# A change to a kernel

A Trainium2 kernel in Tile. Each change is traced through the code before it is run; then its result is given, and at the end why.

## The inputs

From the reference program:

~~~python
D_MODEL = 1024
BATCH = 1
SEQ = 1024
DEPTH = 1
EPS = 1e-6
HG_HEADS = 8
HG_DK = 128
HG_DV = D_MODEL // HG_HEADS
HG_KW = HG_HEADS * HG_DK
HG_VW = HG_HEADS * HG_DV
HG_CHUNK = 32
CONV_WIDTH = D_MODEL
CONV_K = 31
IN_SIZES = (HG_KW, HG_KW, HG_VW, HG_VW, CONV_WIDTH, CONV_WIDTH, D_MODEL, D_MODEL)
IN_SPLITS = tuple(int(s) for s in np.cumsum(IN_SIZES)[:-1])
N_IN = sum(IN_SIZES)
PEER_HEADS = 8
PEER_NKEYS = 128
PEER_EXPERTS = PEER_NKEYS * PEER_NKEYS
PEER_DQ = 256
PEER_TOPK = 16
PEER_BLOCK = 128
kernel_name = 'hybrid_hgrn2_conformer_peer_adaln'
_drawn_inputs = setup_inputs
def setup_inputs(seed: int = 0) -> dict:
    key = jax.random.key(seed)
    ks = jax.random.split(key, 24)
    L = DEPTH
    def nrm(k, shape, scale):
        return jax.random.normal(k, shape, jnp.float32) * scale
    return {
        'x': nrm(ks[0], (BATCH, SEQ, D_MODEL), 1.0),
        'c': nrm(ks[1], (BATCH, D_MODEL), 1.0),
        'ada_w': nrm(ks[2], (L, D_MODEL, 6 * D_MODEL), 0.5 * D_MODEL ** -0.5),
        'ada_b': nrm(ks[3], (L, 6 * D_MODEL), 0.02),
        'norm1_g': 1.0 + nrm(ks[4], (L, D_MODEL), 0.02),
        'w_in': nrm(ks[5], (L, D_MODEL, N_IN), D_MODEL ** -0.5),
        'lb_logits': nrm(ks[6], (L + 1, HG_KW), 0.5),
        'hg_norm_g': 1.0 + nrm(ks[7], (L, HG_VW), 0.02),
        'w_a': nrm(ks[8], (L, HG_VW, D_MODEL), HG_VW ** -0.5),
        'conv_w': nrm(ks[9], (L, CONV_K, CONV_WIDTH), CONV_K ** -0.5),
        'conv_b': nrm(ks[10], (L, CONV_WIDTH), 0.02),
        'conv_ln_g': 1.0 + nrm(ks[11], (L, CONV_WIDTH), 0.02),
        'conv_ln_b': nrm(ks[12], (L, CONV_WIDTH), 0.02),
        'w_b': nrm(ks[13], (L, CONV_WIDTH, D_MODEL), CONV_WIDTH ** -0.5),
        'w_out': nrm(ks[14], (L, D_MODEL, D_MODEL), D_MODEL ** -0.5),
        'norm2_g': 1.0 + nrm(ks[15], (L, D_MODEL), 0.02),
        'peer_wq': nrm(ks[16], (L, D_MODEL, PEER_HEADS * PEER_DQ), D_MODEL ** -0.5),
        'peer_keys': nrm(ks[17], (L, PEER_HEADS, 2, PEER_NKEYS, PEER_DQ // 2), (PEER_DQ // 2) ** -0.5),
        'peer_u': nrm(ks[18], (L, PEER_EXPERTS, D_MODEL), D_MODEL ** -0.5),
        'peer_v': nrm(ks[19], (L, PEER_EXPERTS, D_MODEL), PEER_HEADS ** -0.5),
        'final_g': 1.0 + nrm(ks[20], (D_MODEL,), 0.02),
    }
def setup_inputs(seed=0):
    import zlib
    import numpy as np
    out = dict(_drawn_inputs(seed))
    spreads = {}
    factors = {'ada_b': 3.433,
     'norm1_g': 8.0,
     'hg_norm_g': 22.152,
     'conv_b': 64.0,
     'conv_ln_g': 64.0,
     'conv_ln_b': 64.0,
     'norm2_g': 52.561,
     'final_g': 8.098}
    for name, (base, spread) in spreads.items():
        noise = np.random.default_rng([zlib.crc32(name.encode()), seed]).standard_normal(out[name].shape)
        drawn = base * np.exp(spread * noise) if base else spread * noise
        out[name] = jnp.asarray(drawn.astype(out[name].dtype))
    for name, factor in factors.items():
        out[name] = (out[name] * factor).astype(out[name].dtype)
    return out
~~~

## The kernel

This version passes the check below. Parts that the changes do not touch are left out, as marked.

~~~python
from collections import deque
from contextlib import ExitStack
import numpy as np
import concourse.bass as bass
from concourse import mybir
F32 = mybir.dt.float32
F32R = mybir.dt.float32r
BF16 = mybir.dt.bfloat16
I32 = mybir.dt.int32
U32 = mybir.dt.uint32
AF = mybir.ActivationFunctionType
OP = mybir.AluOpType
AX = mybir.AxisListType
PSUM = bass.MemoryType.PSUM
P = 128
S = 1024
D = 1024
KB = D // P
EPS = 1e-6
TAPS = 31
HALO = TAPS - 1
HEADS = 8
TOPK = 16
NKEYS = 128
T = 512
NB = T // P
CHUNKS = S // T
PASSES = [([0, 1, 2], 3), ([4, 5, 6], 2)]
WIDE = 3
DENSE = [b for bs, nu in PASSES for b in bs[:nu]]
MIXED = [b for bs, nu in PASSES for b in bs[nu:]]
GATHERED = [3, 7]
IGRP = 8
TG = 16
LAG = 2
AHEAD = 2
RATE_PICK = 0.6
RATE_GATHER = 0.2
HASTE = 1.05
LATER = 300
SOONER = 300
REC_BUFS = 2
NORM_RATE = 0.5
NORM_AT = 1
REC_RATE = 2.5
GL_BUFS = 4
BEATS = 2
GAT_BUFS = 3
GAT_MORE = 3
VRAW = 3
TAP_RATE = 0.9
ADA_RATE = 0.15
ROWS = [TOPK // (a + 1) for a in range(TOPK)]
NCAND = sum(ROWS)
LEVELS = [64, 32, 16, 8, 4, 2]
NEG = -3.0e38
LBMIN = 2.0 ** -63
SEL = 4
def bcast_row(ap, n):
    return bass.AP(tensor=ap.tensor, offset=ap.offset, ap=[[0, P], [1, n]])
class Side:
    def __init__(self):
        self.jobs = []
    def start(self, gen, rate):
        self.jobs.append([gen, rate, 0.0, 0])
        return self.jobs[-1]
    def tick(self, tc=None, later=0):
        if tc:
            tc.cur_priority += later
        for job in list(self.jobs):
            job[2] += job[1]
            while job[2] >= 1:
                job[2] -= 1
                job[3] += 1
                if next(job[0], self) is self:
                    self.jobs.remove(job)
                    break
        if tc:
            tc.cur_priority -= later
    def drain(self, n=None):
        while self.jobs and n != 0:
            for _ in self.jobs.pop(0)[0]:
                pass
            n = n and n - 1
    def until(self, ready):
        while not ready():
            for job in list(self.jobs):
                next(job[0], None)
def layer_kernel(tc, a, out):
    def tile_pool(name, bufs, **kw):
        return tc.tile_pool(name=name, bufs=bufs, reuse_waits="tile", **kw)
    nc = tc.nc
    side, rec, norm = Side(), Side(), Side()
    taps, due = deque(), [0.0]
    def work_taps(n):
        while n and taps:
            f, *args = taps.popleft()
            f(*args)
            n -= 1
    beats, seen = deque(maxlen=BEATS), [0]
    def tick():
        code = nc.cur_bb.bb.instructions
        n = len(code)
        for i in range(n - 1, seen[0] - 1, -1):
            if code[i].engine == mybir.EngineType.DVE:
                beats.append(code[i].name)
                break
        side.tick(tc, LATER)
        if len(beats) == BEATS:
            for ins in code[n:]:
                if ins.engine == mybir.EngineType.DVE:
                    tc.add_manual_dep(ins, beats[0], mybir.DependencyInfo(
                        mybir.DependencyClass.NoSync, mybir.DependencyReason.DATA), reason="pace")
        rec.tick(tc, -SOONER)
        norm.tick(tc, -SOONER)
        due[0] = min(due[0] + TAP_RATE, 2.0)
        work_taps(int(due[0]))
        due[0] -= int(due[0])
        seen[0] = len(code)
    ctx = ExitStack()
    with ctx:
        def pool(name, bufs, space=None, right=False):
            kw = {"space": space} if space else {}
            if right:
                kw["side"] = "right"
            return ctx.enter_context(tile_pool(name=name, bufs=bufs, **kw))
        const = pool("const", 1)
        dram = pool("dram", 1, bass.MemoryType.DRAM)
        small = pool("small", 2)
        ctx_gps = ctx.enter_context(ExitStack())
        spare = [ctx_gps.enter_context(tile_pool(name="gps", bufs=1, space=PSUM, side="right"))]
        turn = [0, 0]
        def bank():
            turn[0] += 1
            return spare[turn[0] % len(spare)].tile([P, 4, P], F32, name="gps")
        def cload(name, shape, dt=F32, where=const):
            t = where.tile(shape, dt, name=name)
            nc.sync.dma_start(t, a[name])
            return t
# ... lines 140 to 145 left out
        lmask = const.tile([P, len(LEVELS) + 1, 64], mybir.dt.int8, name="lmask8")
        with tile_pool(name="mask", bufs=1) as mp:
            nc.vector.tensor_copy(lmask, cload("lmask", [P, len(LEVELS) + 1, 64], I32, mp))
        meanw = const.tile([P, P], F32, name="meanw")
        nc.vector.memset(meanw, 1.0 / D)
        state = const.tile([P, HEADS, P], F32, name="state")
        nc.vector.memset(state, 0.0)
        def rstd_of(ssq, n, scale, tag):
            m = small.tile([P, n], F32, name=tag + "m")
            nc.vector.tensor_scalar(m, ssq, scale, EPS, op0=OP.mult, op1=OP.add)
            t = small.tile([P, n], F32, name=tag + "t")
            r = small.tile([P, n], F32, name=tag + "r")
# ... lines 158 to 166 left out
        lb = const.tile([P, KB], F32, name="lb")
        lbc = const.tile([P, KB], F32, name="lbc")
        lmx = small.tile([P, KB], F32, name="lmx")
        le = small.tile([P, 2, KB], F32, name="le")
# ... lines 171 to 179 left out
        rows = dram.tile([8, D], F32, name="rows")
        SH1, A1, G1, SH2, A2, G2 = range(6)
        def ada(js, cols=None):
            with tile_pool(name="ada", bufs=2, side="right") as ap_:
                cT = cload("cT", [P, KB], where=ap_)
                cs = ap_.tile([P, KB], F32, name="cs", bufs=1)
                nc.scalar.activation(cs, cT, AF.Sigmoid)
                nc.vector.tensor_mul(cs, cs, cT)
                csb = ap_.tile([P, KB, P], F32, name="csb", bufs=1)
                nc.vector.tensor_copy(csb, cs[:, :, None].to_broadcast([P, KB, P]))
                for j in js:
                    v, hf = divmod(j, 2)
                    hs = slice(512 * hf, 512 * hf + 512)
                    b = ap_.tile([P, 512], F32, name="adab")
                    nc.sync.dma_start(b, bcast_row(a["ada_b"][512 * j:512 * j + 512], 512))
                    if v in (A1, A2):
                        g = ap_.tile([P, 512], F32, name="adag")
                        nc.sync.dma_start(g, bcast_row(a["norm1_g" if v == A1 else "norm2_g"][hs], 512))
                    ps = bank().rearrange("p x i -> p (x i)")
                    for kh in range(2):
                        w = ap_.tile([P, 4, 512], F32, name="adaw", bufs=3 if cols else 2)
                        nc.sync.dma_start(w, a["ada_w"][j][:, 4 * kh:4 * kh + 4])
                        for k in range(4):
                            nc.tensor.matmul(ps, csb[:, 4 * kh + k], w[:, k], start=kh + k == 0, stop=kh + k == 4)
                        yield
                    r = ap_.tile([P, 512], F32, name="adar")
                    nc.vector.tensor_add(r, ps, b)
                    if v in (A1, A2):
                        nc.vector.scalar_tensor_tensor(r, r, 1.0, g, op0=OP.add, op1=OP.mult)
                    if cols:
                        ps = bank()
                        for x in range(4):
                            nc.tensor.transpose(ps[:, x], r[:, P * x:P * x + P], ident)
                        nc.vector.tensor_copy(cols[v][:, 4 * hf:4 * hf + 4], ps[:, :, 0])
                    else:
                        nc.sync.dma_start(rows[v:v + 1, hs], r[0:1])
        def row(where, i, name, bufs=1):
            t = where.tile([P, D], F32, name=name, bufs=bufs)
            nc.sync.dma_start(t, bcast_row(rows[i], D))
            return t
        def split(hi, lo, src):
            nc.scalar.activation(hi, src, AF.Copy)
            nc.vector.tensor_sub(lo, src, hi.bitcast(F32))
        def transpose_split(pp, src, hi, lo, b):
            for k0 in range(0, KB, 4):
                ps = pp.tile([P, 4, P], F32, name="hps")
                for k in range(4):
                    nc.tensor.transpose(ps[:, k], src[:, P * (k0 + k):P * (k0 + k + 1)], ident)
                d = (slice(None), slice(k0, k0 + 4), slice(P * b, P * b + P))
                split(hi[d], lo[d], ps)
        h1d = dram.tile([S, D], F32, name="h1d")
        u2d = dram.tile([S, D], F32, name="u2d")
        mbd = dram.tile([P, KB, S], F32, name="mbd")
        sgd = dram.tile([P, KB, S], F32, name="sgd")
        cvd = dram.tile([P, KB, S], F32, name="cvd")
        ogd = dram.tile([P, KB, S], F32, name="ogd")
        u2s = dram.tile([len(PASSES), 2, P, KB, P * WIDE], F32, name="u2s")
        wd = dram.tile([S // TG, P, NKEYS, TG], F32, name="wd")
        GQ, GF, GI, GG, GCA, GCB, GGA, GGB = range(8)
        class Mm:
            def __init__(self, mc, plan):
                self.wp = mc.enter_context(tile_pool(name="wp", bufs=4))
                self.acc = mc.enter_context(tile_pool(name="acc", bufs=3, space=PSUM))
                self.hps = mc.enter_context(tile_pool(name="hps", bufs=3, space=PSUM))
                spare.append(mc.enter_context(tile_pool(name="gpx", bufs=1, space=PSUM)))
                mc.callback(spare.pop)
                self.plan = deque(plan)
                self.ready = deque()
                self.ahead = False
            def prepare(self):
                if self.plan:
# ... lines 251 to 253 left out
                    for k in range(2):
                        raw = self.wp.tile([P, 4, 256], F32, name="raw", bufs=2)
                        nc.sync.dma_start(raw, a[name][i][:, 4 * k:4 * k + 4])
                        hi = self.wp.tile([P, 4, 256], F32R, name="whi")
                        lo = self.wp.tile([P, 4, 256], F32R, name="wlo")
                        split(hi, lo, raw)
                        r.append((hi, lo))
                    self.ready.append((name, i, r))
                    tc.cur_priority += SOONER
            def weights(self, name, i):
                if not self.ready:
                    self.prepare()
                n, j, r = self.ready.popleft()
                assert (n, j) == (name, i)
                self.ahead = not self.ready
                return r
            def mm3(self, ps, l, r, step):
                for k in range(KB):
                    nc.tensor.matmul(ps, l(0, k), r(0, k), start=k == 0, stop=False)
                    nc.tensor.matmul(ps, l(0, k), r(1, k), start=False, stop=False)
                    nc.tensor.matmul(ps, l(1, k), r(0, k), start=False, stop=k == KB - 1)
                    if k % step == step - 1:
                        tick()
                if self.ahead:
                    self.ahead = False
                    self.prepare()
            def feat(self, w, m, act):
                s = slice(P * m, P * m + P)
                ps = self.acc.tile([P, T], F32, name="acc")
                self.mm3(ps, lambda i, k: w[k // 4][i][:, k % 4, s],
                         lambda i, k: act[i][k] if isinstance(act[i], list) else act[i][:, k], 2)
                return ps
            def tok(self, ws, bs, act):
                ps = self.acc.tile([P, 2, 256], F32, name="acc")
                for x, (w, b) in enumerate(zip(ws, bs)):
                    s = slice(P * b, P * b + P)
                    self.mm3(ps[:, x], lambda i, k: act[i][:, k, s], lambda i, k: w[k // 4][i][:, k % 4], 4)
                return ps
        def normed(M, where, raw):
            for b in range(S // P):
                xt = where.tile([P, D], F32, name="xt", bufs=2)
                nc.sync.dma_start(xt, a["x"][P * b:P * b + P])
                xn = where.tile([P, D], F32, name="xn", bufs=2)
                ssq = small.tile([P, 1], F32, name="ssq")
# ... lines 298 to 300 left out
                for k0 in range(0, KB, 4):
                    ps = M.hps.tile([P, 4, P], F32, name="hps")
# ... lines 303 to 305 left out
        def modulate(raw, u, cols):
            for c in range(CHUNKS):
                for k in range(KB):
                    t = raw[:, k, T * c:T * c + T]
                    nc.vector.tensor_scalar(t, t, cols[A1][:, k:k + 1], cols[SH1][:, k:k + 1],
                                            op0=OP.mult, op1=OP.add)
                    split(u[c][0][:, k], u[c][1][:, k], t)
        def gate(M, where, u, sec, g, dst):
            wg = M.weights("w_in", 4 * sec + g)
            sg = where.tile([P, 2, S], F32, name="sgo")
            for m in range(2):
                for c in range(CHUNKS):
                    nc.scalar.activation(sg[:, m, T * c:T * c + T], M.feat(wg, m, u[c]), AF.Sigmoid)
            nc.sync.dma_start(dst[:, 2 * g:2 * g + 2], sg)
        def conv_in(M, cp, u, g):
            wb = M.weights("w_in", 4 * GCB + g)
            sg = cp.tile([P, 2, S], F32, name="sg")
            for m in range(2):
                for c in range(CHUNKS):
                    nc.scalar.activation(sg[:, m, T * c:T * c + T], M.feat(wb, m, u[c]), AF.Sigmoid)
            wa = M.weights("w_in", 4 * GCA + g)
            for m in range(2):
                while len(taps) > TAPS * (GL_BUFS - 1):
                    work_taps(1)
                gl = cp.tile([P, HALO + S], F32, name="gl", bufs=GL_BUFS)
                nc.gpsimd.memset(gl[:, :HALO], 0.0)
                for c in range(CHUNKS):
                    ts = slice(T * c, T * c + T)
                    nc.vector.tensor_mul(gl[:, HALO + T * c:HALO + T * c + T], M.feat(wa, m, u[c]), sg[:, m, ts])
                ys = []
                for j in range(TAPS):
                    taps.append((tap, cp, gl, ys, 2 * g + m, j))
        def tap(cp, gl, ys, cb, j):
            if j == 0:
                ys.append(cp.tile([P, S], F32, name="y", bufs=2))
                nc.vector.tensor_scalar(ys[0], gl[:, :S], convw[:, cb, 0:1], vecs[:, 0, cb:cb + 1],
                                        op0=OP.mult, op1=OP.add)
            else:
                nc.vector.scalar_tensor_tensor(ys[0], gl[:, j:j + S], convw[:, cb, j:j + 1], ys[0],
                                               op0=OP.mult, op1=OP.add)
            if j == TAPS - 1:
                nc.sync.dma_start(cvd[:, cb], ys[0])
        def conv_norm(M, cp, c, ch):
            cv = []
            for k in range(KB):
                cv.append(cp.tile([P, T], F32, name="cv", bufs=KB + 1))
                nc.sync.dma_start(cv[k], cvd[:, k, T * c:T * c + T])
            ch += [], []
            yield
            ps = M.hps.tile([P, T], F32, name="hps")
            for k in range(KB):
                nc.tensor.matmul(ps, meanw, cv[k], start=k == 0, stop=k == KB - 1)
            mean = cp.tile([P, T], F32, name="mean")
            nc.scalar.activation(mean, ps, AF.Copy)
            yield
            ps = M.hps.tile([P, T], F32, name="hps")
            for k in range(KB):
                nc.vector.tensor_sub(cv[k], cv[k], mean)
                sq = cp.tile([P, T], F32, name="sq", bufs=2)
                nc.scalar.activation(sq, cv[k], AF.Square)
                nc.tensor.matmul(ps, meanw, sq, start=k == 0, stop=k == KB - 1)
                yield
            vv = cp.tile([P, T], F32, name="sq", bufs=2)
            nc.vector.tensor_scalar(vv, ps, EPS, None, op0=OP.add)
            rs = mean
            nc.scalar.activation(rs, vv, AF.Ln)
            nc.scalar.activation(rs, rs, AF.Exp, scale=-0.5)
            yield
            nc.vector.tensor_mul(vv, vv, rs)
            nc.vector.tensor_mul(vv, vv, rs)
            nc.vector.tensor_scalar(vv, vv, -0.5, 1.5, op0=OP.mult, op1=OP.add)
            nc.vector.tensor_mul(rs, rs, vv)
            for k in range(KB):
                y = cv[k]
                nc.vector.scalar_tensor_tensor(y, y, vecs[:, 1, k:k + 1], rs, op0=OP.mult, op1=OP.mult)
                sq = cp.tile([P, T], F32, name="sq", bufs=2)
                nc.scalar.activation(sq, y, AF.Sigmoid, bias=vecs[:, 2, k:k + 1])
                nc.vector.scalar_tensor_tensor(y, y, vecs[:, 2, k:k + 1], sq, op0=OP.add, op1=OP.mult)
                ch[0].append(cp.tile([P, T], F32R, name=f"chi{k}"))
                ch[1].append(cp.tile([P, T], F32R, name="cv", bufs=KB + 1))
                split(ch[0][k], ch[1][k], y)
                yield
        def conv_out(M, cp, c, ch):
            for g in range(4):
                wy = M.weights("w_b", g)
                for m in range(2):
                    d = mbd[:, 2 * g + m, T * c:T * c + T]
                    sg = cp.tile([P, T], F32, name="sgb")
                    nc.sync.dma_start(sg, d)
                    nc.vector.tensor_mul(sg, M.feat(wy, m, ch), sg)
                    nc.sync.dma_start(d, sg)
        def merge(M, where, c, mg):
            ts = slice(T * c, T * c + T)
            with tile_pool(name="mgt", bufs=2) as mt:
                og = ([mt.tile([P, T], F32R, name=f"oghi{k}", bufs=1) for k in range(KB)], [])
                raw = [mt.tile([P, T], F32, name="oglo", bufs=KB + 1) for _ in range(KB)]
                for k in range(KB):
                    nc.sync.dma_start(raw[k], ogd[:, k, ts])
                for k in range(KB):
                    og[1].append(mt.tile([P, T], F32R, name="oglo", bufs=KB + 1))
                    split(og[0][k], og[1][k], raw[k])
                for g in range(4):
                    wy = M.weights("w_a", g)
                    for m in range(2):
                        k = 2 * g + m
                        sg = mt.tile([P, T], F32, name="sg2")
                        nc.sync.dma_start(sg, sgd[:, k, ts])
                        mb = mt.tile([P, T], F32, name="mb")
# ... lines 414 to 417 left out
        def out_norm(M, c, mg, u2):
            with tile_pool(name="on", bufs=2) as mt:
                grow, arow, shrow = (row(mt, v, f"row{v}") for v in (G1, A2, SH2))
                h = mt.tile([P, NB, D], F32, name="h", bufs=1)
                ssq = [small.tile([P, 2], F32, name=f"ssq{b}") for b in range(NB)]
                last = None
                def turn(b, un):
                    transpose_split(M.hps, un, u2[0], u2[1], b)
                    gb = NB * c + b
                    for n, (blocks, nu) in enumerate(PASSES):
                        if gb in blocks[:nu]:
                            o = P * blocks.index(gb)
                            for x in range(2):
                                nc.sync.dma_start(u2s[n, x, :, :, o:o + P],
                                                  u2[x][:, :, P * b:P * b + P].bitcast(F32))
                for p in range(2):
                    ws = [M.weights("w_out", 2 * p), M.weights("w_out", 2 * p + 1)]
                    cs = slice(512 * p, 512 * p + 512)
                    for b in range(NB):
                        r = slice(T * c + P * b, T * c + P * b + P)
                        xt = mt.tile([P, 512], F32, name="xr")
# ... lines 439 to 456 left out
        def project(M, hp, g, u):
            q = hp.tile([P, 2, T], F32, name="q", bufs=2)
            w = M.weights("w_in", 4 * GQ + g)
            for m in range(2):
                nc.scalar.activation(q[:, m], M.feat(w, m, u), AF.Copy)
            f = hp.tile([P, 2, T], F32, name="f", bufs=2)
            w = M.weights("w_in", 4 * GF + g)
            for m in range(2):
                nc.scalar.activation(f[:, m], M.feat(w, m, u), AF.Sigmoid)
                h = 2 * g + m
                nc.vector.tensor_scalar(f[:, m], f[:, m], lbc[:, h:h + 1], lb[:, h:h + 1], op0=OP.mult, op1=OP.add)
            v = hp.tile([P, NB, 256], F32, name="v", bufs=2)
            w = M.weights("w_in", 4 * GI + g)
            for b in range(0, NB, 2):
                nc.scalar.activation(v[:, b:b + 2], M.tok((w, w), (b, b + 1), u), AF.Copy)
            zg = hp.tile([P, NB, 256], F32, name="zg", bufs=2)
            w = M.weights("w_in", 4 * GG + g)
            for b in range(0, NB, 2):
                ps = M.tok((w, w), (b, b + 1), u)
                nc.scalar.activation(zg[:, b:b + 2], ps, AF.Sigmoid)
                nc.vector.tensor_mul(zg[:, b:b + 2], ps, zg[:, b:b + 2])
            return q, f, v, zg
        def recurs(M, hp, c, u, between):
            scanm = hp.tile([P, P], F32, name="scanm")
            nc.vector.memset(scanm, 1.0)
            for g in range(4):
                z = project(M, hp, g, u)
                rec.drain()
                rec.start(recur(M, hp, g, c, z, scanm), REC_RATE)
                between(g)
        def recur(M, hp, g, c, z, scanm):
            q, f, v, zg = z
            shape = [P, 2, T]
            bc = hp.tile(shape, F32, name="bc")
            e = hp.tile(shape, F32, name="e", bufs=REC_BUFS)
            k = hp.tile(shape, F32, name="k")
# ... lines 493 to 499 left out
            sc = hp.tile([P, 2, NB, P], F32, name="sc")
            def ch(t, m, b):
                return t[:, m, P * b:P * b + P]
            for m in range(2):
                ps = M.hps.tile([P, NB, P], F32, name="hps")
                for b in range(NB):
                    nc.tensor.matmul(ps[:, b], ch(k, m, b), ch(q, m, b), start=True, stop=True)
                yield
                nc.vector.tensor_mul(sc[:, m], ps, ident[:, None, :].to_broadcast([P, NB, P]))
            for li, h in reversed(list(enumerate(LEVELS + [1]))):
                e = hp.tile(shape, F32, name="e", bufs=REC_BUFS)
                qk = hp.tile(shape, F32, name="qk", bufs=REC_BUFS)
# ... lines 512 to 529 left out
                ps = M.hps.tile([P, 2, NB, 64], F32, name="hps")
# ... lines 531 to 542 left out
            e = hp.tile(shape, F32, name="e", bufs=REC_BUFS)
            qk = hp.tile(shape, F32, name="qk", bufs=REC_BUFS)
# ... lines 545 to 548 left out
            el = small.tile([P, 2, NB], F32, name="el")
# ... lines 550 to 556 left out
            for m in range(2):
                ps = M.hps.tile([P, NB, P], F32, name="hps")
                for b in range(NB):
                    nc.tensor.transpose(ps[:, b], ch(e, m, b), ident)
                nc.scalar.activation(kt[:, m], ps, AF.Copy)
            o = q.rearrange("p m t -> p (m t)").rearrange("p (b c) -> p b c", c=256)
            for m in range(2):
                h = 2 * g + m
                ps = M.hps.tile([P, NB, P], F32, name="hps")
                for b in range(NB):
                    vb = v[:, b, P * m:P * m + P]
                    nc.tensor.matmul(ps[:, b], sc[:, m, b], vb, start=True, stop=False)
                    nc.tensor.matmul(ps[:, b], ch(qk, m, b), state[:, h], start=False, stop=True)
                    pu = M.hps.tile([P, P], F32, name="hps")
                    nc.tensor.matmul(pu, kt[:, m, b], vb, start=True, stop=True)
# ... lines 572 to 576 left out
            hrow = hp.tile([P, 256], F32, name="hrow")
# ... lines 578 to 580 left out
            ssq = small.tile([P, 2 * NB], F32, name="hssq")
# ... lines 582 to 587 left out
            for _ in range(6):
                yield
            yield from recur_end(M, hp, g, o, c)
        def recur_end(M, hp, g, o, c):
            for m in range(2):
                ps = M.hps.tile([P, NB, P], F32, name="hps")
                for b in range(NB):
                    nc.tensor.transpose(ps[:, b], o[:, b, P * m:P * m + P], ident)
                yield
                og = hp.tile([P, T], F32, name="og")
                nc.scalar.activation(og, ps.rearrange("p b t -> p (b t)"), AF.Copy)
                nc.sync.dma_start(ogd[:, 2 * g + m, T * c:T * c + T], og)
        def topk(vals, idx, src, work):
            nc.vector.max(vals[:, 0:8], src)
            nc.vector.max_index(idx[:, 0:8], vals[:, 0:8], src)
            nc.vector.match_replace(work, vals[:, 0:8], src, NEG)
            nc.vector.max(vals[:, 8:16], work)
            nc.vector.max_index(idx[:, 8:16], vals[:, 8:16], work)
        def ask(M, c, u2):
            with tile_pool(name="ask", bufs=2, side="right") as rt:
                keys = rt.tile([P, 2 * HEADS, NKEYS], F32, name="keys", bufs=1)
                nc.sync.dma_start(keys, a["keysT"])
                sv = [peer.tile([P, 2 * HEADS, TOPK], F32, name=f"sv{b}") for b in range(NB)]
                si = [peer.tile([P, 2 * HEADS, TOPK], mybir.dt.uint16, name=f"si{b}") for b in range(NB)]
                for h in range(HEADS):
                    w = M.weights("wq", h)
                    for m in range(2):
                        l = 2 * h + m
                        qt = rt.tile([P, T], F32, name="qt")
                        nc.scalar.activation(qt, M.feat(w, m, u2), AF.Copy)
                        ps = M.hps.tile([P, NB, P], F32, name="hps")
                        for b in range(NB):
                            nc.tensor.matmul(ps[:, b], qt[:, P * b:P * b + P], keys[:, l], start=True, stop=True)
                        st = rt.tile([P, NB, P], F32, name="st")
                        nc.scalar.activation(st, ps, AF.Copy)
                        for b in range(NB):
                            wk = rt.tile([P, P], F32, name="wk")
                            topk(sv[b][:, l], si[b][:, l], st[:, b], wk)
                return {NB * c + b: (sv[b], si[b]) for b in range(NB)}
        def own(b):
            return b if b in GATHERED else b % NB
        def select(sp, b, sv, si):
            n = HEADS * TOPK
            tab = sp.tile([P, 2, TOPK, SEL * TOPK], BF16, name="tab")
            for x in range(2):
                nc.scalar.activation(tab[:, x], tri[:, x, :, None].to_broadcast([P, TOPK, SEL * TOPK]), AF.Copy)
            fi = sp.tile([P, 2 * HEADS, TOPK], BF16, name="fi")
            nc.vector.tensor_copy(fi, si)
            s4 = sv.rearrange("p (h x) k -> p h x k", x=2)
            cand = sp.tile([P, HEADS, NCAND], F32, name="cand")
# ... lines 638 to 647 left out
            ts = sp.tile([P, HEADS, TOPK], F32, name="ts")
            pos = sp.tile([P, HEADS, TOPK], U32, name="pos")
            for h in range(HEADS):
                wk = sp.tile([P, NCAND], F32, name="wk2", bufs=2)
                topk(ts[:, h], pos[:, h], cand[:, h], wk)
                yield
            tx = sp.tile([P, HEADS, TOPK], F32, name="tx")
            nc.vector.tensor_sub(tx, ts, ts[:, :, 0:1].to_broadcast([P, HEADS, TOPK]))
            nc.scalar.activation(ts, tx, AF.Exp)
            pf = sp.tile([P, n], BF16, name="pf")
            nc.vector.tensor_copy(pf, pos.rearrange("p h k -> p (h k)"))
            yield
            ij = peer.tile([P, 2, n], F32, name=f"ij{own(b)}")
            m = SEL * TOPK
            f4 = fi.rearrange("p (h x) k -> p x k h", x=2)
            def rows(v):
                return v[:, None, :].to_broadcast([P, TOPK, m])
            def lookup(dst, one, x, hs):
                ix = sp.tile([P, TOPK, SEL, TOPK], BF16, name="ix")
                nc.scalar.activation(ix, f4[:, x, :, hs, None].to_broadcast([P, TOPK, SEL, TOPK]), AF.Copy)
                ix = ix.rearrange("p a h k -> p a (h k)")
                nc.vector.tensor_mul(ix, one, ix)
                total(dst, ix)
            def total(dst, v):
                for w in (8, 4, 2):
                    nc.vector.tensor_add(v[:, :w], v[:, :w], v[:, w:2 * w])
                nc.vector.tensor_add(dst, v[:, 0], v[:, 1])
            for x in range(HEADS // SEL):
                hs = slice(SEL * x, SEL * x + SEL)
                cs = slice(m * x, m * x + m)
                ge = sp.tile([P, TOPK + 1, m], BF16, name="ge")
                nc.vector.memset(ge[:, TOPK], 0.0)
                nc.vector.tensor_tensor(ge[:, :TOPK], rows(pf[:, cs]), tab[:, 0], op=OP.is_ge)
                one = sp.tile([P, TOPK, m], BF16, name="one")
# ... lines 682 to 684 left out
                col = sp.tile([P, m], BF16, name="col")
# ... lines 686 to 693 left out
            sm = small.tile([P, HEADS], F32, name="sm")
            nc.vector.tensor_reduce(sm, ts, axis=AX.X, op=OP.add)
            nc.vector.reciprocal(sm, sm)
            gate = peer.tile([P, HEADS, TOPK], F32, name=f"gate{own(b)}")
# ... lines 698 to 700 left out
        def numbers(ij):
            n = HEADS * TOPK
            ei = gats[0].tile([P, n], I32, name="ei", bufs=2)
            ef = gats[0].tile([P, n], F32, name="ef", bufs=1)
            nc.vector.scalar_tensor_tensor(ef, ij[:, 0], float(NKEYS), ij[:, 1], op0=OP.mult, op1=OP.add)
            nc.vector.tensor_copy(ei, ef)
            return ei
        def line():
            turn[1] += 1
            return gats[turn[1] % len(gats)].tile([P, D], F32, name="gt")
        def gathered(table, ei, j):
            gt = line()
            nc.gpsimd.indirect_dma_start(out=gt, out_offset=None, in_=a[table],
                                         in_offset=bass.IndirectOffsetOnAxis(ap=ei[:, j:j + 1], axis=0))
            return gt
        def gather_u(b):
# ... lines 717 to 721 left out
            ut = gats[0].tile([P, D], F32, name="ut", bufs=1)
            nc.sync.dma_start(ut, u2d[P * b:P * b + P])
            act = gats[0].tile([P, n], F32, name="act", bufs=1)
# ... lines 725 to 732 left out
        def gather_v(b):
            y = gats[0].tile([P, D], F32, name="yg", bufs=1)
# ... lines 735 to 746 left out
        def spread(sp, b, ij, w):
# ... lines 748 to 750 left out
            tr = sp.tile([P, 3, P], F32, name="tr")
# ... lines 752 to 754 left out
            for n in range(P // 4 + 2):
                if out_:
                    ps, c = out_
                    if c % TG == 0:
                        wt = sp.tile([P, NKEYS, TG], F32, name="wt")
# ... lines 760 to 769 left out
                if n < P // 4:
                    oj = sp.tile([P, 4, P], F32, name="oj", bufs=2)
                    oi = sp.tile([P, 4, P], F32, name="oi", bufs=2)
# ... lines 773 to 782 left out
        done, weighed, picked, number, fin, gats = set(), set(), {}, {}, {}, []
        def pick(res):
            sp = ctx.enter_context(tile_pool(name="spr", bufs=1, side="right"))
            for c in range(CHUNKS):
                blocks = range(NB * c, NB * c + NB)
                for b in sorted(blocks, key=lambda b: (b not in MIXED, b not in GATHERED or c, b)):
                    while b not in res:
                        yield
                    with tile_pool(name="sel", bufs=1, side="right") as sl:
                        picked[b] = yield from select(sl, b, *res[b])
                gats.append(ctx.enter_context(tile_pool(
                    name=f"gat{c}", bufs=GAT_MORE if c else GAT_BUFS, side="right")))
                for b in sorted(blocks, key=lambda b: (b in MIXED, b)):
                    if b not in GATHERED:
                        while b in MIXED and b not in weighed:
                            yield
                        yield from spread(sp, b, *picked[b])
        def gather():
            first, later = GATHERED[0], GATHERED[1:]
            yield from gather_u(first)
            v = gather_v(first)
            for _ in v:
# ... lines 805 to 807 left out
            for b in MIXED:
                yield from gather_u(b)
            yield from v
            for b in later:
                yield from gather_u(b)
                yield from gather_v(b)
        def dense(fc):
            n = P * WIDE
            lag = AHEAD + LAG
            end = len(PASSES) * NKEYS
            yps = fc.enter_context(tile_pool(name="yps", bufs=1, space=PSUM))
            ups = fc.enter_context(tile_pool(name="ups", bufs=1, space=PSUM))
            dp = fc.enter_context(tile_pool(name="dp", bufs=2))
            up = fc.enter_context(tile_pool(name="up", bufs=2))
            fin["grow"] = row(dp, G2, "g2row")
            fin["fg"] = dp.tile([P, D], F32, name="fg", bufs=1)
            nc.sync.dma_start(fin["fg"], bcast_row(a["final_g"], D))
            raw_u, raw_v, cut_u, cut_v, acts, wg, ws, u2, ys = ({} for _ in range(9))
            def cut(pool, raw, name, shape, bufs=2):
                hi = pool.tile(shape, F32R, name=name + "hi", bufs=bufs)
                lo = pool.tile(shape, F32R, name=name + "lo", bufs=bufs)
                split(hi, lo, raw)
                return hi, lo
            def cut_half(s, kh):
                if s < end:
                    cut_u[s, kh] = cut(up, raw_u[s][:, 4 * kh:4 * kh + 4], "u", [P, 4, P], 4)
            def tokens(p):
                m = P * PASSES[p][1]
                for kh in range(2):
                    u2[kh] = up.tile([P, 2, 4, n], F32R, name=f"u2{kh}", bufs=1)
                    for x in range(2):
                        nc.sync.dma_start(u2[kh][:, x, :, :m].bitcast(F32), u2s[p, x, :, 4 * kh:4 * kh + 4, :m])
            def dots(s):
                m = P * PASSES[s // NKEYS][1]
                ps = ups.tile([P, n], F32, name="ups")
# ... lines 843 to 853 left out
                acts[s] = dp.tile([P, n // TG, TG], F32, name="act", bufs=AHEAD + 2)
                nc.scalar.activation(acts[s][:, :m // TG], ps[:, :m].rearrange("p (b t) -> p b t", t=TG), AF.Gelu)
            def weigh(s):
                m = P * PASSES[s // NKEYS][1] // TG
                w = wg[s // IGRP][:, :, s % IGRP]
                nc.vector.tensor_mul(w[:, :m], w[:, :m], acts.pop(s)[:, :m])
                hi = dp.tile([P, n], F32R, name="whi", bufs=LAG + 1)
                lo = dp.tile([P, n], F32R, name="wlo", bufs=LAG + 1)
                split(hi.rearrange("p (b t) -> p b t", t=TG), lo.rearrange("p (b t) -> p b t", t=TG), w)
                ws[s] = hi, lo
            def add(s):
                p, i = divmod(s, NKEYS)
                whi, wlo = ws.pop(s)
                vhi, vlo = cut_v.pop(s)
                first, last = i == 0, i == NKEYS - 1
                for x, b in enumerate(PASSES[p][0]):
                    r = slice(P * x, P * x + P)
                    if first:
                        ys[x] = [yps.tile([P, 512], F32, name=f"y{x}{dh}") for dh in range(2)]
                    for dh in range(2):
                        c = slice(512 * dh, 512 * dh + 512)
                        nc.tensor.matmul(ys[x][dh], whi[:, r], vhi[:, c], start=first, stop=False)
                        nc.tensor.matmul(ys[x][dh], whi[:, r], vlo[:, c], start=False, stop=False)
                    for dh in range(2):
                        c = slice(512 * dh, 512 * dh + 512)
                        nc.tensor.matmul(ys[x][dh], wlo[:, r], vhi[:, c], start=False, stop=last)
                    if last:
                        y = line()
                        for dh in range(2):
                            c = slice(512 * dh, 512 * dh + 512)
                            nc.vector.tensor_mul(y[:, c], ys[x][dh], fin["grow"][:, c])
                        side.start(finish(b, y), 0.5)
                    else:
                        tick()
            for s in range(-IGRP, end + lag):
                if s == -IGRP:
                    tokens(0)
                j = s - AHEAD + IGRP - 2
                if 0 <= j < end and j % IGRP == 0:
                    blocks = PASSES[j // NKEYS][0]
                    i = j % NKEYS
                    if i == 0:
                        side.until(lambda: done.issuperset(blocks))
                    t0 = P * blocks[0] // TG
                    wg[j // IGRP] = dp.tile([P, n // TG, IGRP, TG], F32, name="wgrp")
# ... lines 899 to 901 left out
                if 0 <= j < end:
                    raw_u[j] = up.tile([P, KB, P], F32, name="uraw", bufs=2)
                    nc.sync.dma_start(raw_u[j], a["peer_uT"][j % NKEYS])
                j = s - lag + 3
                if 0 <= j < end:
                    i = j % NKEYS
                    raw_v[j] = dp.tile([P, D], F32, name="vraw", bufs=VRAW)
# ... lines 909 to 913 left out
                if 0 <= j < end:
                    cut_v[j] = cut(dp, raw_v.pop(j), "v", [P, D])
                if 0 <= s < end:
                    if s and s % NKEYS == 0:
                        tokens(s // NKEYS)
                    dots(s)
# ... lines 920 to 923 left out
        def finish(b, y):
            ht = line()
            nc.sync.dma_start(ht, h1d[P * b:P * b + P])
            yield
            nc.vector.tensor_add(y, y, ht)
            yield
            ssq = small.tile([P, 1], F32, name="fssq")
            nc.scalar.activation(ht, y, AF.Square, accum_out=ssq)
            yield
            r = rstd_of(ssq, 1, 1.0 / D, "rs")
            nc.vector.scalar_tensor_tensor(y, y, r, fin["fg"], op0=OP.mult, op1=OP.mult)
            nc.sync.dma_start(out[P * b:P * b + P], y)
        res = {}
        plan = [("w_in", 4 * sec + g) for g in range(4) for sec in (GCB, GCA, GGB, GGA)]
        plan += [("w_in", 4 * sec + g) for g in range(4) for sec in (GQ, GF, GI, GG)]
        def whole(name, n=4):
            return [(name, g) for g in range(n)]
# ... lines 941 to 943 left out
        with ExitStack() as mc:
            M = Mm(mc, plan)
            u1p, u0c = mc.enter_context(ExitStack()), ExitStack()
            pools = (u0c.enter_context(tile_pool(name="u0p", bufs=1, side="right")),
                     u1p.enter_context(tile_pool(name="u1p", bufs=1)))
            def tiles(where, names):
                return [where.tile([P, KB, T], F32R, name=n) for n in names]
            u = [tiles(p, ("uhi", "ulo")) for p in pools]
            with tile_pool(name="un", bufs=1) as un:
                raw = un.tile([P, KB, S], F32, name="rawx")
                normed(M, un, raw)
                cols = {v: un.tile([P, KB], F32, name=f"col{v}") for v in (SH1, A1)}
                for _ in ada((2, 3, 0, 1), cols):
                    pass
                side.start(ada((4, 5, 6, 7, 8, 9, 10, 11)), ADA_RATE)
                modulate(raw, u, cols)
            with tile_pool(name="cv", bufs=1) as cp:
                for g in range(4):
                    conv_in(M, cp, u, g)
                    gate(M, cp, u, GGB, g, mbd)
                    gate(M, cp, u, GGA, g, sgd)
                work_taps(len(taps))
            side.drain()
            def rest(c):
                with tile_pool(name="u2p", bufs=1) as up:
                    u2 = tiles(up, ("u2hi", "u2lo"))
                    with tile_pool(name="mgp", bufs=1) as gp:
                        mg = tiles(gp, ("mhi", "mlo"))
                        merge(M, gp, c, mg)
                        out_norm(M, c, mg, u2)
                    if c:
                        side.until(lambda: len(picked) == NB)
                    res.update(ask(M, c, u2))
            u1d = dram.tile([2, P, KB, T], F32, name="u1d")
            for x in range(2):
                nc.sync.dma_start(u1d[x], u[1][x].bitcast(F32))
            u1p.close()
            with tile_pool(name="hg", bufs=1) as hp:
                ch = []
                cp = u0c.enter_context(tile_pool(name="cn", bufs=1, side="right"))
                recurs(M, hp, 0, u[0], lambda g: g == NORM_AT and norm.start(
                    conv_norm(M, cp, 0, ch), NORM_RATE))
                norm.drain()
                conv_out(M, cp, 0, ch)
                u0c.close()
                rec.drain()
            peer = pool("peer", 1, right=True)
            rest(0)
            picks = side.start(pick(res), RATE_PICK)
            gathers = side.start(gather(), RATE_GATHER)
            with tile_pool(name="hg", bufs=1) as hp:
                with tile_pool(name="u1q", bufs=1) as up:
                    u1 = tiles(up, ("u1hi", "u1lo"))
                    for x in range(2):
                        nc.sync.dma_start(u1[x].bitcast(F32), u1d[x])
                    recurs(M, hp, 1, u1, lambda g: None)
                with tile_pool(name="cn", bufs=1) as cp:
                    ch = []
                    for _ in conv_norm(M, cp, 1, ch):
                        tick()
                    conv_out(M, cp, 1, ch)
                    rec.drain()
            rest(1)
        with ExitStack() as fc:
            steps, blocks = HEADS * TOPK, [b for bs, nu in PASSES for b in bs]
            total = S // P * (1 + HEADS + 1 + 3 * HEADS // SEL + 1) + len(blocks) * (P // 4 + 2)
            picks[1] = (total - picks[3]) / (7 * (NKEYS - 6)) * HASTE
            total = steps * (len(MIXED) + 2 * len(GATHERED))
            gathers[1] = (total - gathers[3]) / (7 * (len(PASSES) * NKEYS - 8)) * HASTE
            dense(fc)
            side.drain()
def prepare(i):
    f = np.float32
# ... lines 1017 to 1041 left out
    d["tri"] = np.tile(np.stack([starts, np.arange(TOPK)]).astype(f), (P, 1, 1))
    d["iota"] = np.tile(np.arange(P, dtype=f), (P, 1))
    return {k: np.ascontiguousarray(v) for k, v in d.items()}
def kernel(**inputs):
# ... lines 1046 to 1051 left out
    for name, v in arrays.items():
        args[name] = nc.dram_tensor(f"in_{name}_dram", v.shape, mybir.dt.from_np(v.dtype), kind="ExternalInput").ap()
    out = nc.dram_tensor("out_0_dram", (S, D), F32, kind="ExternalOutput").ap()
# ... lines 1055 to 1059 left out
~~~

## The check

Each version is built for the chip and then run in the instruction-level simulator with its race detector on. The run must end, and the outputs must be finite and agree with the reference within bounds. A version can fail by a data race, a semaphore race, a deadlock, NaN or inf, wrong values, a read of memory that it has not written, or a refusal by the build. The simulator fills memory that was never written with NaN and refuses most reads of bytes that still belong to an earlier tile. Tile gives a tile its slot at its first write; tiles of one tag take their slots in the order in which the code first writes them, while other ready work may be reordered; a deadlock over slots is found when the kernel is built. The race detector takes semaphore waits and drains, with what follows from them, as order. Queue order serves between TensorE's matmuls and transposes, except in the row-tile case below; on another engine it does not order a compute instruction's write after an earlier compute instruction's read, whatever the distance. It also counts as data races, when nothing orders them, two engines on one PSUM bank and 32-partition quadrant, reads included; two matmuls from different row tiles of one tiling mode into one bank and quadrant; and two Pool instructions in which different Q7 cores both read or both write the same 16 partitions, the cores being counted from each operand's start partition. A wait on an engine's compute instruction covers its earlier compute instructions. Most reads of SBUF or PSUM bytes last written under another tensor's name are refused, padding included.

## Change 1, to the kernel above

~~~diff
--- before.py
+++ after.py
@@ -42,11 +42,13 @@
 REC_BUFS = 2
 NORM_RATE = 0.5
 NORM_AT = 1
-REC_RATE = 2.5
+END_WAIT = 12
+ACC = 2
+REC_RATE = 1.4
 GL_BUFS = 4
 BEATS = 2
-GAT_BUFS = 3
-GAT_MORE = 3
+GAT_BUFS = 2
+GAT_MORE = 4
 VRAW = 3
 TAP_RATE = 0.9
 ADA_RATE = 0.15
@@ -90,7 +92,7 @@
     def tile_pool(name, bufs, **kw):
         return tc.tile_pool(name=name, bufs=bufs, reuse_waits="tile", **kw)
     nc = tc.nc
-    side, rec, norm = Side(), Side(), Side()
+    side, rec, norm, tail = Side(), Side(), Side(), Side()
     taps, due = deque(), [0.0]
     def work_taps(n):
         while n and taps:
@@ -113,6 +115,7 @@
                         mybir.DependencyClass.NoSync, mybir.DependencyReason.DATA), reason="pace")
         rec.tick(tc, -SOONER)
         norm.tick(tc, -SOONER)
+        tail.tick()
         due[0] = min(due[0] + TAP_RATE, 2.0)
         work_taps(int(due[0]))
         due[0] -= int(due[0])
@@ -239,8 +242,8 @@
         class Mm:
             def __init__(self, mc, plan):
                 self.wp = mc.enter_context(tile_pool(name="wp", bufs=4))
-                self.acc = mc.enter_context(tile_pool(name="acc", bufs=3, space=PSUM))
-                self.hps = mc.enter_context(tile_pool(name="hps", bufs=3, space=PSUM))
+                self.acc = mc.enter_context(tile_pool(name="acc", bufs=ACC, space=PSUM))
+                self.hps = mc.enter_context(tile_pool(name="hps", bufs=6 - ACC, space=PSUM))
                 spare.append(mc.enter_context(tile_pool(name="gpx", bufs=1, space=PSUM)))
                 mc.callback(spare.pop)
                 self.plan = deque(plan)
@@ -481,6 +484,7 @@
             nc.vector.memset(scanm, 1.0)
             for g in range(4):
                 z = project(M, hp, g, u)
+                tail.drain()
                 rec.drain()
                 rec.start(recur(M, hp, g, c, z, scanm), REC_RATE)
                 between(g)
@@ -559,7 +563,7 @@
                 for b in range(NB):
                     nc.tensor.transpose(ps[:, b], ch(e, m, b), ident)
                 nc.scalar.activation(kt[:, m], ps, AF.Copy)
-            o = q.rearrange("p m t -> p (m t)").rearrange("p (b c) -> p b c", c=256)
+            o = hp.tile([P, NB, 256], F32, name="o")
             for m in range(2):
                 h = 2 * g + m
                 ps = M.hps.tile([P, NB, P], F32, name="hps")
@@ -585,10 +589,10 @@
             o4 = o.rearrange("p b (m c) -> p (b m) c", c=P)
             nc.vector.tensor_mul(o4, o4, r[:, :, None].to_broadcast([P, 2 * NB, P]))
             nc.vector.tensor_mul(o, o, zg)
-            for _ in range(6):
-                yield
-            yield from recur_end(M, hp, g, o, c)
+            tail.start(recur_end(M, hp, g, o, c), 1)
         def recur_end(M, hp, g, o, c):
+            for _ in range(END_WAIT):
+                yield
             for m in range(2):
                 ps = M.hps.tile([P, NB, P], F32, name="hps")
                 for b in range(NB):
@@ -957,12 +961,12 @@
                     pass
                 side.start(ada((4, 5, 6, 7, 8, 9, 10, 11)), ADA_RATE)
                 modulate(raw, u, cols)
-            with tile_pool(name="cv", bufs=1) as cp:
-                for g in range(4):
-                    conv_in(M, cp, u, g)
-                    gate(M, cp, u, GGB, g, mbd)
-                    gate(M, cp, u, GGA, g, sgd)
-                work_taps(len(taps))
+            cvc = ExitStack()
+            cp = cvc.enter_context(tile_pool(name="cv", bufs=1, side="right"))
+            for g in range(4):
+                conv_in(M, cp, u, g)
+                gate(M, cp, u, GGB, g, mbd)
+                gate(M, cp, u, GGA, g, sgd)
             side.drain()
             def rest(c):
                 with tile_pool(name="u2p", bufs=1) as up:
@@ -980,13 +984,19 @@
             u1p.close()
             with tile_pool(name="hg", bufs=1) as hp:
                 ch = []
-                cp = u0c.enter_context(tile_pool(name="cn", bufs=1, side="right"))
-                recurs(M, hp, 0, u[0], lambda g: g == NORM_AT and norm.start(
-                    conv_norm(M, cp, 0, ch), NORM_RATE))
+                def between(g):
+                    if g == NORM_AT:
+                        work_taps(len(taps))
+                        cvc.close()
+                        ch.append(u0c.enter_context(tile_pool(name="cn", bufs=1, side="right")))
+                        ch.append([])
+                        norm.start(conv_norm(M, *ch[:1], 0, ch[1]), NORM_RATE)
+                recurs(M, hp, 0, u[0], between)
                 norm.drain()
-                conv_out(M, cp, 0, ch)
+                conv_out(M, ch[0], 0, ch[1])
                 u0c.close()
                 rec.drain()
+                tail.drain()
             peer = pool("peer", 1, right=True)
             rest(0)
             picks = side.start(pick(res), RATE_PICK)
@@ -1003,6 +1013,7 @@
                         tick()
                     conv_out(M, cp, 1, ch)
                     rec.drain()
+                    tail.drain()
             rest(1)
         with ExitStack() as fc:
             steps, blocks = HEADS * TOPK, [b for bs, nu in PASSES for b in bs]
~~~

### Trace

**1. The hunks in order.**
- Constants: `END_WAIT = 12`, `ACC = 2`, `REC_RATE` 2.5 to 1.4, `GAT_BUFS` 3 to 2, `GAT_MORE` 3 to 4. The last two size tag `gt` in pools `gat0` and `gat1`.
- A fourth `Side`, `tail`, ticked after `norm`.
- PSUM pools: `acc` 3 to 2 banks, `hps` 3 to 4.
- `recurs` drains `tail` before `rec`.
- `o` becomes a tile of `hp` with tag `o` (one buffer, 4 KiB) instead of a view of `q`.
- `recur` ends with `tail.start(...)`; `recur_end` waits 12 steps first.
- Pool `cv` moves to the right side and stays open into `recurs`. The taps left over run there.
- `between` flushes the taps, closes `cv`, opens `cn` and starts `conv_norm`.
- Two `tail.drain()` calls are added.

**2. PSUM count.** `gps` 1, `gpx` 1, `acc` 2 and `hps` 4 make 8 banks, as 1+1+3+3 did. The Trainium skill's PSUM page gives 8 banks per partition, so this fits.

Can two `acc` banks jam? Each printed `M.feat` or `M.tok` result is consumed by the next one or two instructions, before another result is asked for. The body of `out_norm` is partly left out. On the printed lines one is held at a time.

**3. Right-side stack.** `u0p` is entered, then `cv`. The second `ada` generator enters its pool at its first step, which at rate 0.15 is about the seventh tick, inside `conv_in`. The stack is then `u0p, cv, ada`.

`ada` has ended at the latest with `side.drain()`, before anything else closes, leaving `cv` on top. At `g == 1`, `cvc.close()` pops it and `cn` goes on `u0p`; `u0c.close()` pops `cn`, then `u0p`. On the left, `u1p.close()` finds `u1p` on top, since `un` has closed. Both sides close in stack order.

**4. Leftover taps.** Do any use `cv` after its close? `work_taps(len(taps))` empties the queue directly before `cvc.close()`. `conv_norm` is started after that, so its reads of `cvd` follow all eight writes in code, and Tile tracks that tile. `gl` was filled in `conv_in`, its halo by the memset.

**5. Arguments.** `ch` becomes `[cn, []]`. `conv_norm(M, *ch[:1], 0, ch[1])` binds `cp`, `c = 0` and the inner list, which `ch += [], []` extends in place. `conv_out(M, ch[0], 0, ch[1])` therefore receives two lists of eight tiles. The later `ch = []` comes after the last call of `between`.

**6. `tail` by hand.** For g=0 the queue is empty and `recur(0)` starts. During `project(1)`, `recur(0)` may finish and start its tail; otherwise `rec.drain()` finishes it and the tail runs during `project(2)`. `tail.drain()` there closes it at the latest. After g=3, `rec.drain()` precedes `tail.drain()` on both paths, inside `hg` and before `rest` reads `ogd`. No end is lost.

**7. Tile `o`.** Its writes are in lines 572 to 576, left out. The view it replaces had the same shape, and the printed multiplications and transposes follow that loop. Could the old contents of `q` have been needed? As the target of a result they would have been wrong before too. `scalar` and `vector` write SBUF legally here.

The next `o` waits for the preceding tail's transposes, which come 12 to 14 ticks after the start. The yields in the level loop are left out. Should the new `o` come first in code, the tail still needs only one `hps` bank, and `ps` and `pu` do not occupy all four for good.

**8. `hps` holders.** The variance `ps` of `conv_norm` lives over many ticks, the tail's over one, and `recur` holds `ps` with one `pu`. That is four of four. None of these needs another's later bank to be released, so a waiting claim ends.

**9. Space.** `cv` takes sgo 8192, sg 8192, gl 4×4216 and y 2×4096, about 41 KB. `cn` takes 9×2048 + 2048 + 4096 + 8×2048 + 2048, about 43 KB, so the longer life of `cv` stays below the later `cn`. In the second half `o` adds 4096 bytes and `gat0` gives up 4096. In `dense` the two `gat` pools keep their sum.

**10. Two slots in `gat0`.** `line()` alternates by `turn[1] % len(gats)`. At the last `add` of a pass, three `y = line()` follow each other without a tick, since `tick()` stands in the `else`. At the end of pass 0 each `finish` runs at 0.5, so the three `ht = line()` come together on the second tick.

With no gather line between and `y0` in `gat0`: `gat0` gets y0, y2, ht1; `gat1` gets y1, ht0, ht2. ht1 waits for y0, whose chain needs only ht0. It closes.

With `y0` in `gat1`: `gat0` gets y1, ht0, ht2, and ht0 is released by finish 0. It closes too.

**11. One gather line between.** The `gathers` job stands before the finishes in `side.jobs`. Its rate is at most 640/1736×1.05, about 0.39, so up to one step falls in the two ticks at the end of pass 0.

With y0 and y2 in `gat0`, that line goes to `gat1` and ht0 goes to `gat0`. y0 cannot be released without ht0. y2 cannot be released without ht2, whose first write follows ht0's in the same tag. This would be a slot cycle that three buffers did not have.

With y0 in `gat1`, its four slots hold y0, y2, ht0 and ht2, and no cycle arises. Which case occurs depends on the parity of the gather lines issued so far and on the job's fraction. `gather_u`, `gather_v` and the middle of `gather` are left out, so neither can be counted here.

**12. End of pass 1.** `HASTE` is meant to finish the gathers some 5% early. With none between, step 10 applies and closes.

**13. Weighing.** No order, bank or initialisation fault is found. The riskiest new access for a pass is `conv_norm`'s `cn` tiles on the bytes of `cv`, closed by `work_taps(len(taps))` before `cvc.close()`. The one open fault is the `gat0` cycle of step 11. It needs one parity together with exactly one intervening gather line, perhaps one chance in three. The forecast is a pass, with a build-time deadlock as the rival.

Verdict before the run: it passes the check (chance of passing: 63 in 100).

### Result

The version deadlocked.

~~~text
DeadlockException: Deadlock detected!
Tile gt_27843 (needed by I-27844, InstDMACopy from kernel.py::930) is waiting for a slot of tag 'gt' (without tag= or offset=, a tile's tag is its name) of pool 'gat0' (bufs=2); all of that tag's slots are held by gt_27790, gt_27808.
Tile gt_28127 (needed by I-28130, InstDMACopy from kernel.py::717) is waiting for a slot of tag 'gt' (without tag= or offset=, a tile's tag is its name) of pool 'gat1' (bufs=4); all of that tag's slots are held by gt_27799, gt_27845, gt_28006, gt_28076.
If the tiles on a line above must be live at the same time, raise bufs= for their tag or give some of them another tag.
  line 1066, in kernel: with _tile.TileContext(nc, schedule_with_timeline_sim=True) as tc:
~~~

## Why change 1 failed

Another version passed the same check. Against the failing version:

~~~diff
--- before.py
+++ after.py
@@ -48,7 +48,7 @@
 GL_BUFS = 4
 BEATS = 2
 GAT_BUFS = 2
-GAT_MORE = 4
+GAT_MORE = 3
 VRAW = 3
 TAP_RATE = 0.9
 ADA_RATE = 0.15
@@ -563,6 +563,7 @@
                 for b in range(NB):
                     nc.tensor.transpose(ps[:, b], ch(e, m, b), ident)
                 nc.scalar.activation(kt[:, m], ps, AF.Copy)
+            tail.drain()
             o = hp.tile([P, NB, 256], F32, name="o")
             for m in range(2):
                 h = 2 * g + m
@@ -823,6 +824,7 @@
             ups = fc.enter_context(tile_pool(name="ups", bufs=1, space=PSUM))
             dp = fc.enter_context(tile_pool(name="dp", bufs=2))
             up = fc.enter_context(tile_pool(name="up", bufs=2))
+            fin["pool"] = dp
             fin["grow"] = row(dp, G2, "g2row")
             fin["fg"] = dp.tile([P, D], F32, name="fg", bufs=1)
             nc.sync.dma_start(fin["fg"], bcast_row(a["final_g"], D))
@@ -882,7 +884,7 @@
                         c = slice(512 * dh, 512 * dh + 512)
                         nc.tensor.matmul(ys[x][dh], wlo[:, r], vhi[:, c], start=False, stop=last)
                     if last:
-                        y = line()
+                        y = fin["pool"].tile([P, D], F32, name="yf", bufs=2)
                         for dh in range(2):
                             c = slice(512 * dh, 512 * dh + 512)
                             nc.vector.tensor_mul(y[:, c], ys[x][dh], fin["grow"][:, c])
@@ -926,7 +928,7 @@
                 if s - lag >= 0:
                     add(s - lag)
         def finish(b, y):
-            ht = line()
+            ht = fin["pool"].tile([P, D], F32, name="hf", bufs=1)
             nc.sync.dma_start(ht, h1d[P * b:P * b + P])
             yield
             nc.vector.tensor_add(y, y, ht)
~~~

The settled rule is that a tile takes its slot at its first write, and tiles of one tag are first written in code order.

Counted from the hunk headers, the message's `kernel.py::930` is the `h1d` load in `finish`, and `kernel.py::717` the indirect load in `gathered`. `gt_27790`, `gt_27799` and `gt_27808` stand nine numbers apart, which is one tile, two `tensor_mul` and the next block's six matmuls in the last `add`: they are y0, y1 and y2 of one pass, alternating `gat0`, `gat1`, `gat0` through `turn[1] % len(gats)`. Without another line, ht0 would fall in `gat1`; the message puts `gt_27843` in `gat0`, so an odd number of gather lines, likely one, came between.

With `GAT_BUFS = 2`, y0 and y2 hold both slots. y0 leaves only after `nc.vector.tensor_add(y, y, ht)`, which needs ht0. y2 needs ht2, which follows ht0 in the tag. That is the cycle. `gt_27799` and `gt_27845` are likely y1 and ht1, stuck because tag `fssq`, also first written in order, must serve finish 0 first. The `gat1` line is likely a consequence.

The passing kernel's third `gat0` slot would admit ht0 in this case. The repair takes y and ht out of `line()`: `yf` has two buffers and `hf` one, both in `dp` through `fin["pool"]`. y0 and ht0 then never compete for one tag, so this is a cure.

On a chip. The build stops while the instructions are being ordered, so no program exists and nothing reaches a chip.

The trace in hindsight. Step 11 derived the failing cycle: y0 and y2 in `gat0`, one gather line between, ht0 back in `gat0`. Step 13 then set it at "perhaps one chance in three" and forecast a pass, though no other fault was left.

The trace's own figure shows how ordinary the case is: 640/1736×1.05 is about 0.39 per tick at most, so over two ticks up to about 0.77 gather lines, and one of the two parities is fatal. The printed `else: tick()` puts three `y = line()` in a row, and the old three slots held y0, y2 and ht0 in that case. `GAT_BUFS = 2` removed the slot that closed it, and no printed line keeps the gather job out of those two ticks.

Step 11 also left out that finish 1 waits on `fssq`, so y1 and ht1 stay in `gat1` too. Step 7 let a new `o` precede the old tail in code; whether that alone would jam is not run, and the passing version has `tail.drain()` before `o`.

To carry over. When a change takes a buffer from a tag shared by turns between interleaved jobs, place the tiles for both parities and with one extra tile between. If one case makes a tile wait for a slot whose holders need that same tile, count it as a fault unless a printed line excludes it.
